# A change to a kernel

A Trainium2 kernel in Tile. Each change is traced through the code before it is run; then its result is given, and at the end why.

## The inputs

From the reference program:

~~~python
D_MODEL = 1024
BATCH = 1
SEQ = 1024
DEPTH = 1
GRID_W = 64
CTX_LEN = 256
HEAD_DIM = 128
N_Q_HEADS = 8
N_KV_HEADS = 2
Q_PER_KV = N_Q_HEADS // N_KV_HEADS
Q_BLOCK = 128
ROPE_THETA = 10000.0
GLA_HEADS = 4
GLA_DK = D_MODEL // (2 * GLA_HEADS)
GLA_DV = D_MODEL // GLA_HEADS
GLA_GATE_RANK = 16
GLA_GATE_NORM = 16.0
GLA_CHUNK = 64
D_FF = 4 * D_MODEL
EPS = 1e-6
IN_SIZES = (
    N_KV_HEADS * HEAD_DIM,
    N_KV_HEADS * HEAD_DIM,
    GLA_HEADS * GLA_DK,
    GLA_HEADS * GLA_DV,
    GLA_GATE_RANK,
    GLA_GATE_RANK,
    N_Q_HEADS * HEAD_DIM,
    GLA_HEADS * GLA_DK,
    GLA_HEADS * GLA_DV,
    D_MODEL,
    D_MODEL,
)
N_CTX_GROUPS = 6
D_IN = int(sum(IN_SIZES))
IN_OFFSETS = tuple(int(o) for o in np.cumsum(IN_SIZES)[:-1])
CTX_COLS = int(sum(IN_SIZES[:N_CTX_GROUPS]))
kernel_name = 'hybrid_gqa_gla_dit_layer'
_drawn_inputs = setup_inputs
def setup_inputs(seed: int = 0) -> dict:
    key = jax.random.key(seed)
    ks = jax.random.split(key, 24)
    f32 = jnp.float32
    def nrm(k, shape, scale=1.0):
        return jax.random.normal(k, shape, f32) * scale
    L, D = DEPTH, D_MODEL
    return {
        'x': nrm(ks[0], (BATCH, SEQ, D)),
        'c': nrm(ks[1], (BATCH, D)),
        'ctx': nrm(ks[2], (BATCH, CTX_LEN, D)),
        'c_ctx': nrm(ks[3], (D,)),
        'w_ada': nrm(ks[4], (L, D, 6 * D), 0.5 * D ** -0.5),
        'b_ada': nrm(ks[5], (L, 6 * D), 0.02),
        'norm1': 1.0 + nrm(ks[6], (L, D), 0.02),
        'w_in': nrm(ks[7], (L, D, D_IN), D ** -0.5),
        'q_norm': 1.0 + nrm(ks[8], (L, HEAD_DIM), 0.02),
        'k_norm': 1.0 + nrm(ks[9], (L, HEAD_DIM), 0.02),
        'w_gk_fwd': nrm(ks[10], (L, GLA_GATE_RANK, GLA_HEADS * GLA_DK), GLA_GATE_RANK ** -0.5),
        'b_gk_fwd': nrm(ks[11], (L, GLA_HEADS * GLA_DK), 0.1),
        'w_gk_bwd': nrm(ks[12], (L, GLA_GATE_RANK, GLA_HEADS * GLA_DK), GLA_GATE_RANK ** -0.5),
        'b_gk_bwd': nrm(ks[13], (L, GLA_HEADS * GLA_DK), 0.1),
        'gla_norm': 1.0 + nrm(ks[14], (L, GLA_DV), 0.02),
        'w_br_attn': nrm(ks[15], (L, N_Q_HEADS * HEAD_DIM, D), (N_Q_HEADS * HEAD_DIM) ** -0.5),
        'w_br_gla': nrm(ks[16], (L, GLA_HEADS * GLA_DV, D), (GLA_HEADS * GLA_DV) ** -0.5),
        'w_out': nrm(ks[17], (L, D, D), D ** -0.5),
        'norm2': 1.0 + nrm(ks[18], (L, D), 0.02),
        'w_mlp1': nrm(ks[19], (L, D, D_FF), D ** -0.5),
        'w_mlp2': nrm(ks[20], (L, D_FF, D), D_FF ** -0.5),
    }
def setup_inputs(seed=0):
    import zlib
    import numpy as np
    out = dict(_drawn_inputs(seed))
    spreads = {}
    factors = {'ctx': 5.289,
     'c_ctx': 4.573,
     'norm1': 8.0,
     'q_norm': 32.884,
     'k_norm': 29.904,
     'w_gk_fwd': 3.789,
     'b_gk_fwd': 8.0,
     'w_gk_bwd': 4.127,
     'b_gk_bwd': 8.0,
     'gla_norm': 21.574,
     'norm2': 17.989}
    for name, (base, spread) in spreads.items():
        noise = np.random.default_rng([zlib.crc32(name.encode()), seed]).standard_normal(out[name].shape)
        drawn = base * np.exp(spread * noise) if base else spread * noise
        out[name] = jnp.asarray(drawn.astype(out[name].dtype))
    for name, factor in factors.items():
        out[name] = (out[name] * factor).astype(out[name].dtype)
    return out
~~~

## The kernel

This version passes the check below. Parts that the changes do not touch are left out, as marked.

~~~python
from contextlib import ExitStack
import concourse.bass as bass
import concourse.tile as tile
from concourse import mybir
from concourse.masks import make_identity
F32 = mybir.dt.float32
F32R = mybir.dt.float32r
I32 = mybir.dt.int32
U8 = mybir.dt.uint8
AF = mybir.ActivationFunctionType
ALU = mybir.AluOpType
AX = mybir.AxisListType
PSUM = bass.MemoryType.PSUM
DRAM = bass.MemoryType.DRAM
P = 128
T = 1024
TC = 256
D = 1024
KT = D // P
NT = T // P
HD = 128
DFF = 4096
EPS = 1e-6
# ... lines 24 to 32 stand in the diff
def merge(main, filler, n_main):
    tot = sum(n for n, _ in filler)
    done_m = done_f = 0
    alive = True
    for n, g in filler:
        for _ in g():
            done_f += 1
            while alive and done_m * tot < done_f * n_main:
                try:
                    next(main)
# ... lines 43 to 45 left out
    run_all(main)
def along(filler, extra, n):
    def g():
        for i, _ in enumerate(filler[1]()):
            if i < n:
                next(extra, None)
            yield
    return filler[0], g
class Layer:
    def __init__(self, ctx, tc, a, out, dbg=None):
        self.ctx, self.tc, self.nc, self.a, self.out = ctx, tc, tc.nc, a, out
# ... lines 57 to 63 stand in the diff
        self.n += 1
        return f"{s}_{self.n}"
    def S(self, dt=F32, shape=(P, 1024)):
        return self.sp.tile(list(shape), dt, tag="S", name=self.nm("S"), bufs=NS)
    def G(self, dt=F32, shape=(P, 1024)):
        return self.sp.tile(list(shape), dt, tag="G", name=self.nm("G"), bufs=NG)
    def t(self, tag, shape, dt=F32, bufs=2):
        return self.sp.tile(list(shape), dt, tag=tag, name=self.nm(tag), bufs=bufs)
    def m1(self, dt=F32, shape=(P, 256)):
        return self.t("m1", shape, dt, bufs=10)
    def ty(self):
        return self.t("ty", (P, 16), bufs=14)
    def m2(self, dt=F32, shape=(P, 512)):
        return self.t("m2", shape, dt, bufs=6)
    def ps(self, tag, shape=(P, 512)):
        tag = self.ptag.get(tag, tag)
        return self.pp.tile(list(shape), F32, tag=tag, name=self.nm(tag), bufs=self.pbufs[tag])
    def psum_phase(self, name, bufs):
        self.pbufs = bufs
        self.ptag = {}
        return self.tc.tile_pool(name=name, bufs=1, space=PSUM)
# ... lines 85 to 87 left out
    def move(self, dst, src):
        self.nc.sync.dma_start(dst.bitcast(F32), src.bitcast(F32))
    def rsqrt(self, x, n):
        nc = self.nc
        y = self.ty()
        u = self.ty()
        y, u = y[:, :n], u[:, :n]
        yi = y.bitcast(I32)
        nc.vector.tensor_scalar(yi, x.bitcast(I32), 1, None, op0=ALU.logical_shift_right)
        nc.vector.tensor_scalar(yi, yi, -1, 0x5F3759DF, op0=ALU.mult, op1=ALU.add)
        for _ in range(5):
            nc.vector.tensor_tensor(u, y, y, op=ALU.mult)
            nc.vector.scalar_tensor_tensor(u, u, -0.5, x, op0=ALU.mult, op1=ALU.mult)
            nc.vector.scalar_tensor_tensor(y, u, 1.5, y, op0=ALU.add, op1=ALU.mult)
        return y
    def load_w(self, *srcs):
        w, load = self.begin_w(*srcs)
        for i in range(2):
            load(i)
        return w
    def begin_w(self, *srcs):
        nc = self.nc
        na, nb = srcs[0].shape[1], sum(x.shape[2] for x in srcs)
        hi = self.t("whi", (P, na, nb), F32R)
        lo = self.t("wlo", (P, na, nb), F32R)
        def load(i):
            s = slice(i * na // 2, (i + 1) * na // 2)
            raw = self.t("wraw", (P, na // 2, nb), bufs=2)
            b = 0
            for x in srcs:
                nc.sync.dma_start(raw[:, :, b:b + x.shape[2]], x[:, s, :])
                b += x.shape[2]
            nc.scalar.copy(hi[:, s, :], raw)
            self.lo_engine.tensor_tensor(lo[:, s, :], raw, hi[:, s, :].bitcast(F32), op=ALU.subtract)
        return (hi, lo), load
    def w_in_cols(self, *c0):
        n = 256 // len(c0)
        return [self.a["w_in"][:, c:c + n].rearrange("(k p) c -> p k c", p=P) for c in c0]
    def w_in_chunk(self, *c0):
        return self.load_w(*self.w_in_cols(*c0))
    def mm3(self, out, lh, ll, rh, rl, first, last):
        nc = self.nc
        nc.tensor.matmul(out, lh, rh, start=first, stop=False)
        nc.tensor.matmul(out, lh, rl, start=False, stop=False)
        nc.tensor.matmul(out, ll, rh, start=False, stop=last)
    def fm(self, w, c0, acts, out, ks=range(KT)):
        for k in ks:
            ah, al = acts[k]
            self.mm3(out, w[0][:, k, c0:c0 + P], w[1][:, k, c0:c0 + P], ah, al, k == 0, k == len(acts) - 1)
    def tm(self, w, acts, out):
        for k, (ah, al) in enumerate(acts):
            self.mm3(out, ah, al, w[0][:, k, :], w[1][:, k, :], k == 0, k == len(acts) - 1)
    def hilo(self, hi, lo, src):
        self.nc.scalar.copy(hi, src)
        self.nc.vector.tensor_tensor(lo, src, hi.bitcast(F32), op=ALU.subtract)
    def hx(self, t0, n):
        return [(h[:, t0:t0 + n], l[:, t0:t0 + n]) for h, l in self.hxT]
    def hc(self, t0, n):
        return [(self.hcT[0][k // 4][:, k % 4, t0:t0 + n], self.hcT[1][k // 4][:, k % 4, t0:t0 + n]) for k in range(KT)]
    def constants(self):
        nc, cp = self.nc, self.cp
        self.vec = cp.tile([P, NV], F32, name="vec")
        nc.sync.dma_start(self.vec, self.a["vecs"])
        self.ident = cp.tile([P, P], F32, name="ident")
        make_identity(nc, self.ident)
        self.ones = cp.tile([P, P], F32, name="ones")
        nc.vector.memset(self.ones, 1.0)
        self.reset = cp.tile([P, T], U8, name="reset")
        nc.vector.memset(self.reset, 1)
        nc.vector.memset(self.reset.rearrange("p (c t) -> p c t", t=P)[:, :, 0:1], 0)
    def prologue(self):
        nc, a, vec = self.nc, self.a, self.vec
# ... lines 160 to 164 left out
        w_ada = a["w_ada"].rearrange("r (j c) -> r j c", c=D)
# ... lines 166 to 173 left out
        sc = vec[:, V_C:V_C + 16]
        th = self.cp.tile([P, 16], F32, name="th")
        nc.scalar.activation(th, sc, AF.Tanh, scale=0.5)
        nc.vector.tensor_scalar(th, th, 0.5, 0.5, op0=ALU.mult, op1=ALU.add)
# ... lines 178 to 182 left out
        ssq = self.S()
        for k in range(KT):
            if k == 0:
                nc.scalar.activation(ssq, xt[0], AF.Square)
            else:
                sq = self.S()
                nc.scalar.activation(sq, xt[k], AF.Square)
                nc.vector.tensor_tensor(ssq, ssq, sq, op=ALU.add)
        rs, after = self.token_rstd(ssq)
# ... lines 192 to 233 left out
        with self.tc.issue_after(after.ins):
            rb, after = self.on_all(rs)
# ... lines 236 to 246 left out
        def product(k, j):
            w, c, t = (w0, w1)[j // 4], (j // 2 % 2) * P, j % 2 * 512
            h, l = self.hxT[k]
            self.mm3(p[j], w[0][:, k, c:c + P], w[1][:, k, c:c + P], h[:, t:t + 512], l[:, t:t + 512], k == 0, k == KT - 1)
# ... lines 251 to 266 left out
        cn, sink = self.context_norm(), self.gate_sink(0, 0)
# ... lines 268 to 284 left out
    def token_rstd(self, ssq):
        nc = self.nc
        n = ssq.shape[1] // P
        pss = self.ps("a")
        for i in range(n):
            after = nc.tensor.matmul(pss[:, i:i + 1], ssq[:, i * P:(i + 1) * P], self.ones[:, 0:1], start=True, stop=True)
        ms = self.ty()[:, :n]
        nc.vector.tensor_scalar(ms, pss[:, :n], 1.0 / D, EPS, op0=ALU.mult, op1=ALU.add)
        return self.rsqrt(ms, n), after
    def on_all(self, rs):
        nc = self.nc
        rb = []
        for i in range(rs.shape[1]):
            if i % 4 == 0:
                rb.append(self.ps("a"))
            after = nc.tensor.transpose(rb[-1][:, (i % 4) * P:(i % 4 + 1) * P], rs[:, i:i + 1].broadcast_to([P, P]), self.ident)
        return rb, after
# ... lines 302 to 314 left out
        rs, _ = self.token_rstd(ssc)
        rb, _ = self.on_all(rs)
# ... lines 317 to 326 left out
        raw = self.m1(shape=(P, 2, P))
# ... lines 328 to 331 left out
        hi, lo = self.m1(F32R, (P, 2, P)), self.m1(F32R, (P, 2, P))
        nc.scalar.copy(hi, raw)
        nc.gpsimd.tensor_tensor(lo, raw, hi.bitcast(F32), op=ALU.subtract)
# ... lines 335 to 337 left out
        raw = self.m1(shape=(P, KT, 32))
# ... lines 339 to 371 left out
        for s, _ in todo:
# ... lines 373 to 433 left out
        sq = self.m2(shape=(P, 4, HD))
        nc.scalar.activation(sq, kx, AF.Square)
        ss = self.ty()[:, :4]
        nc.vector.tensor_reduce(ss, sq, axis=AX.X, op=ALU.add)
# ... lines 438 to 460 left out
        for cb in range(2):
            yield from self.fm_block(w, cb, sink)
    def fm_block(self, w, cb, sink):
        for th in range(2):
# ... lines 465 to 501 left out
        def sink(cb, th, p):
            if th == 0:
                s[0] = self.S()
            v = s[0][:, th * 512:(th + 1) * 512]
            self.nc.scalar.activation(v, p, AF.Tanh, scale=0.5)
            if th == 1:
                self.nc.gpsimd.tensor_scalar(s[0], s[0], 0.5, 0.5, op0=ALU.mult, op1=ALU.add)
                self.nc.sync.dma_start(self.sg[which][2 * c + cb], s[0])
# ... lines 510 to 519 left out
        A, Ab = self.G(), self.m1(shape=(P, NT, 32))
# ... lines 521 to 612 left out
        ss = self.ty()[:, :NT]
# ... lines 614 to 640 left out
    def proj_go(self, h):
        nc = self.nc
        def g():
# ... lines 644 to 646 left out
            def finish():
# ... lines 648 to 652 left out
                for f in range(2):
                    if tp % 2 == 0:
                        gt[f] = (self.m2(F32R), self.m2(F32R))
                    hi, lo = (x[:, (tp % 2) * 256:(tp % 2 + 1) * 256] for x in gt[f])
                    src = pt[:, f * 256:(f + 1) * 256]
# ... lines 658 to 662 left out
            def sink(tp, p):
                if pend:
                    finish()
                th = self.m2(shape=(P, 2, 256))
                pv = p.rearrange("p (a d) -> p a d", d=256)
                nc.scalar.activation(th, pv, AF.Tanh, scale=0.5)
                nc.vector.scalar_tensor_tensor(th, th, 1.0, pv, op0=ALU.add, op1=ALU.mult)
                for i in range(2):
                    c = 2 * tp + i
                    nc.vector.scalar_tensor_tensor(th[:, i, :], o[c // 4][:, c % 4, :], r[:, c:c + 1], th[:, i, :], op0=ALU.mult, op1=ALU.mult)
                pend.append((tp, th))
# ... lines 674 to 677 left out
    def proj_v(self):
        def g():
            vx = [(self.G(F32R, (P, 4, 256)), self.G(F32R, (P, 4, 256))) for _ in range(2)]
            def sink(tp, p):
                hi, lo = (x[:, 2 * (tp % 2):2 * (tp % 2) + 2, :] for x in vx[tp // 2])
                self.hilo(hi, lo, p.rearrange("p (a d) -> p a d", d=256))
                if tp % 2:
                    for j in range(2):
                        self.move(self.vD[tp // 2][j], vx[tp // 2][j])
            yield from self.proj_tm(C_AV, sink)
        return (8, g)
    def rope_tables(self):
        nc, a = self.nc, self.a
        cs = [self.G(shape=(P, NT, HD)) for _ in range(2)]
# ... lines 692 to 703 left out
    def proj_qk(self, c0, rt, done):
# ... lines 705 to 710 left out
        def tail():
            ss = self.ty()
            y = []
            for i in range(2):
                sq = self.G(shape=(P, 8, HD))
# ... lines 716 to 720 left out
            for i in range(2):
                xh = x[i].rearrange("p a (h d) -> p (a h) d", d=HD)
# ... lines 723 to 736 left out
            for h in range(2):
                hi, lo = self.G(F32R), self.G(F32R)
# ... lines 739 to 746 left out
    def proj_k(self):
        def done(h, hi, lo):
            for j, t in enumerate((hi, lo)):
                self.move(self.kD[j][h], t)
        return self.proj_qk(C_AK, self.rt[1], done)
    def proj_q(self, c):
        def done(h, hi, lo):
            for j, t in enumerate((hi, lo)):
                self.move(self.qT[j][2 * c + h], t)
        return self.proj_qk(C_AQ + c * 256, self.rt[0], done)
    def in_projection(self):
        nc = self.nc
        with self.psum_phase("pin", {"g": 4, "a": 4}) as self.pp:
            self.lo_engine = nc.gpsimd
            self.gk, self.gq, self.gv, self.o, self.orstd, self.wg = {}, {}, {}, {}, {}, {}
            w1, sink = self.prologue()
# ... lines 763 to 782 left out
    def kv_load(self, kv):
        new = self.S if kv else self.G
        K = [new(F32R), new(F32R)]
        V = [new(F32R, (P, NT, HD)), new(F32R, (P, NT, HD))]
        for j in range(2):
            self.move(K[j], self.kD[j][kv])
        for j in range(2):
            for i in range(2):
                self.move(V[j][:, 4 * i:4 * i + 4, :], self.vD[i][j][:, :, kv * HD:(kv + 1) * HD])
        return K, V
    def q_load(self, kv, qb):
        q = [self.m2(F32R, (P, 4, P)) for _ in range(2)]
        for j in range(2):
            self.move(q[j], self.qT[j][4 * kv:4 * kv + 4, :, qb * P:(qb + 1) * P].rearrange("h d t -> d h t"))
        return q
    def attention_loads(self):
        self.q0 = self.q_load(0, 0)
        self.kvs = [self.kv_load(0), None]
        self.kc, self.vc = self.S(F32R, (P, 2, 512)), self.S(F32R, (P, 2, 512))
        self.move(self.kc, self.kcD)
        self.move(self.vc, self.vcD)
    def attention(self, tail, gate):
        nc = self.nc
        with self.psum_phase("pat", {"s": 2, "sc": 1, "b": 3}) as self.pp:
# ... lines 807 to 813 stand in the diff
                st["sum"] = self.ty()[:, :8].rearrange("p (h s) -> p h s", s=2)
                st["P"] = []
                nb = self.ty()[:, :4]
                mx = self.ty()[:, :12]
                for h in range(4):
                    main, cx = smain[h % 2], scx[:, (h % 2) * 256:(h % 2 + 1) * 256]
                    for o in (0, 512):
                        d = main[:, o:o + 512]
                        self.mm3(d, q[0][:, h, :], q[1][:, h, :], K[0][:, o:o + 512], K[1][:, o:o + 512], True, True)
                        nc.vector.tensor_reduce(mx[:, 3 * h + o // 512:3 * h + o // 512 + 1], d, axis=AX.X, op=ALU.max)
                        yield
                    d = cx
                    self.mm3(d, q[0][:, h, :], q[1][:, h, :], kc[:, 0, kv * TC:(kv + 1) * TC], kc[:, 1, kv * TC:(kv + 1) * TC], True, True)
                    nc.vector.tensor_reduce(mx[:, 3 * h + 2:3 * h + 3], d, axis=AX.X, op=ALU.max)
                    nc.vector.tensor_reduce(nb[:, h:h + 1], mx[:, 3 * h:3 * h + 3], axis=AX.X, op=ALU.max, negate=True)
                    st["todo"].append((h, nb, main, cx))
                    yield
            def exponentials(st):
                h, nb, main, cx = st["todo"].pop(0)
                pm, pc = self.G(), self.m1()
# ... lines 834 to 836 left out
            def transposed(st, kt):
                pt = self.ps("b")
                for h, (pm, pc) in enumerate(st["P"]):
                    src = pm[:, kt * P:(kt + 1) * P] if kt < NT else pc[:, (kt - NT) * P:(kt - NT + 1) * P]
# ... lines 841 to 844 left out
            def reciprocals(st):
                r = self.ty()[:, :4]
                nc.vector.tensor_tensor(r, st["sum"][:, :, 0], st["sum"][:, :, 1], op=ALU.add)
                nc.vector.reciprocal(r, r)
                pt = self.ps("b")
                for h in range(4):
                    nc.tensor.transpose(pt[:, h * P:(h + 1) * P], r[:, h:h + 1].broadcast_to([P, P]), self.ident)
                st["r"] = self.m2()
                nc.scalar.copy(st["r"], pt)
            def values(kv, qb, st, kt):
                if kt == 0:
                    st["pv"] = self.ps("b")
                V = st["V"]
                if kt < NT:
                    vh, vl = V[0][:, kt, :], V[1][:, kt, :]
                else:
                    vh, vl = (vc4[:, j, kt - NT, kv * HD:(kv + 1) * HD] for j in range(2))
                pT = st.pop(kt)
                self.mm3(st["pv"], vh, vl, pT[:, 0, :], pT[:, 1, :], kt == 0, kt == NT + 1)
                if kt < NT + 1:
                    return
# ... lines 866 to 879 stand in the diff
                kv, qb = blocks[n]
                return {"todo": [], "K": kvs[kv][0], "V": kvs[kv][1], "q": self.q_load(kv, qb) if n else self.q0}
            st = start(0)
            def first():
                for _ in scores(0, st):
                    if st["todo"]:
                        exponentials(st)
                    next(tail, None)
                    yield
                run_all(tail)
            self.lo_engine = nc.vector
            merge(first(), [gate], 12)
            self.lo_engine = nc.gpsimd
            late = []
            for n, (kv, qb) in enumerate(blocks):
                nxt, sg = None, iter(())
                if n == 4:
                    kvs[1] = self.kv_load(1)
                if n + 1 < len(blocks):
                    nxt = start(n + 1)
                    sg = scores(blocks[n + 1][0], nxt)
                done = 0
# ... lines 902 to 917 left out
    def modulation(self):
        nc, a = self.nc, self.a
        for v in range(4):
            accs = []
            for j in range(4):
                c0 = (2 + v) * D + j * 256
                acc = self.m1()
                for i in range(4):
                    raw = self.m2(shape=(P, 2, 256))
                    nc.sync.dma_start(raw, a["w_ada"][i * 256:(i + 1) * 256, c0:c0 + 256].rearrange("(k p) c -> p k c", p=P))
                    for k in range(2):
                        sk = self.silu[:, 2 * i + k, 0:1]
                        if i == 0 and k == 0:
                            nc.vector.tensor_scalar(acc, raw[:, k, :], sk, None, op0=ALU.mult)
                        else:
                            nc.vector.scalar_tensor_tensor(acc, raw[:, k, :], sk, acc, op0=ALU.mult, op1=ALU.add)
                accs.append(acc)
                yield
            yield
            p = self.ps("a")[:, :256]
            for j in range(4):
                nc.tensor.matmul(p[32 * j:32 * j + 32, :], self.ones[:, 0:32], accs[j], start=True, stop=True, tile_position=(0, 32 * j))
            row = self.m1()
# ... lines 941 to 1109 stand in the diff
        self.glaT = [d("gla_hi", [KT, P, T], F32R), d("gla_lo", [KT, P, T], F32R)]
        self.modD = d("mod", [4, D], F32)
        self.kcD, self.vcD = d("kc", [P, 2, 512], F32R), d("vc", [P, 2, 512], F32R)
# ... lines 1113 to 1118 stand in the diff
        self.lmask = cp.tile([P, 5, 32], U8, name="lmask")
        lm = self.m1(shape=(P, 5, 32))
        nc.sync.dma_start(lm, a["lmask"])
        nc.gpsimd.tensor_copy(self.lmask, lm)
        self.ident2 = cp.tile([P, 32], F32, name="ident2")
        nc.sync.dma_start(self.ident2, a["ident2"])
        self.gnh = cp.tile([P, 2], F32, name="gnh")
        nc.vector.tensor_scalar(self.gnh, self.vec[:, V_GN:V_GN + 2], 0.5, None, op0=ALU.mult)
        self.gq_b = cp.tile([P, HD], F32, name="gq_b")
        self.gk_b = cp.tile([P, HD], F32, name="gk_b")
        nc.gpsimd.dma_start(self.gq_b, a["q_norm"].broadcast_to([P, HD]))
        nc.gpsimd.dma_start(self.gk_b, a["k_norm"].broadcast_to([P, HD]))
        nc.gpsimd.tensor_scalar(self.gq_b, self.gq_b, HD ** -0.5, None, op0=ALU.mult)
# ... lines 1132 to 1140 stand in the diff
_INS = ['x', 'c', 'ctx', 'c_ctx', 'w_ada', 'b_ada', 'norm1', 'w_in', 'q_norm', 'k_norm', 'w_gk_fwd', 'b_gk_fwd', 'w_gk_bwd', 'b_gk_bwd',
        'gla_norm', 'w_br_attn', 'w_br_gla', 'w_out', 'norm2', 'w_mlp1', 'w_mlp2']
def host_arrays(inputs):
    import numpy as np
# ... lines 1145 to 1156 stand in the diff
    cos, sin = np.cos(ang), np.sin(ang)
    arr['rope_cos'] = np.stack([cos, cos], axis=2).reshape(T, HD)
    arr['rope_sin'] = np.stack([-sin, sin], axis=2).reshape(T, HD)
    r, s = np.arange(P)[:, None] % 32, np.arange(32)
    arr['lmask'] = np.stack([(r // (2 * m) == s // (2 * m)) & (r // m != s // m) for m in LEVELS[:5]], axis=1).astype(np.float32)
    arr['ident2'] = (2.0 * (r == s)).astype(np.float32)
    return {n: np.ascontiguousarray(v) for n, v in arr.items()}
def kernel(**inputs):
    import numpy as np
    import concourse.bacc as bacc
    from concourse.bass_utils import run_bass_kernel_spmd
# ... lines 1168 to 1175 stand in the diff
~~~

## The check

Each version is built for the chip and then run in the instruction-level simulator with its race detector on. The run must end, and the outputs must be finite and agree with the reference within bounds. A version can fail by a data race, a semaphore race, a deadlock, NaN or inf, wrong values, a read of memory that it has not written, or a refusal by the build. The simulator fills memory that was never written with NaN and refuses most reads of bytes that still belong to an earlier tile. Tile gives a tile its slot at its first write; tiles of one tag take their slots in the order in which the code first writes them, while other ready work may be reordered; a deadlock over slots is found when the kernel is built.

## Change 1, to the kernel above

~~~diff
--- before.py
+++ after.py
@@ -24,9 +24,10 @@
 C_AK, C_AV, C_GK, C_GV, C_LR = 0, 256, 512, 1024, 2048
 C_AQ, C_GQ, C_GO, C_GA, C_GG = 2080, 3104, 3616, 4640, 5664
 LEVELS = (16, 8, 4, 2, 1, 64, 32)
-V_C, V_CC, V_SH1, V_SC1, V_N1, V_N2, V_SH2, V_SC2, V_BF, V_BB, V_GN = 0, 8, 16, 24, 32, 40, 48, 56, 64, 68, 72
-NV = 74
+V_C, V_CC, V_SH1, V_SC1, V_N1, V_N2, V_SH2, V_SC2, V_BF, V_BB, V_GN, V_GT = 0, 8, 16, 24, 32, 40, 48, 56, 64, 68, 72, 74
+NV = 90
 NS, NG = 19, 16
+NU, NW, NM = 31, 8, 9
 def run_all(g):
     for _ in g:
         pass
@@ -57,7 +58,6 @@
         self.dbg = dbg or {}
         e = ctx.enter_context
         self.cp = e(tc.tile_pool(name="cp", bufs=1))
-        self.sp = e(tc.tile_pool(name="sp", bufs=2))
         self.dp = e(tc.tile_pool(name="dp", bufs=1, space=DRAM))
         self.n = 0
     def nm(self, s):
@@ -807,7 +807,6 @@
             self.ptag = {"g": "b", "a": "b"}
             smain, scx = [self.ps("s", (P, 1024)) for _ in range(2)], self.ps("sc")
             kc, vc = self.kc, self.vc
-            self.at = [[None, None] for _ in range(4)]
             vc4 = vc.rearrange("p j (t d) -> p j t d", d=256)
             def scores(kv, st):
                 K, q = st["K"], st["q"]
@@ -866,14 +865,10 @@
                 rb = st["r"]
                 nc.vector.tensor_tensor(rb, st["pv"], rb, op=ALU.mult)
                 rv = rb.rearrange("p (h t) -> p h t", t=P)
-                th, t0 = qb // 4, (qb % 4) * P
-                for i in range(2):
-                    hp = 2 * kv + i
-                    if qb % 4 == 0:
-                        new = self.G if kv and th else self.S
-                        self.at[hp][th] = (new(F32R, (P, 2, 512)), new(F32R, (P, 2, 512)))
-                    hi, lo = (x[:, :, t0:t0 + P] for x in self.at[hp][th])
-                    self.hilo(hi, lo, rv[:, 2 * i:2 * i + 2, :])
+                at = self.S(F32R, (P, 2, 4, P))
+                self.hilo(at[:, 0], at[:, 1], rv)
+                for j in range(2):
+                    self.move(self.atT[j][4 * kv:4 * kv + 4, :, qb * P:(qb + 1) * P].rearrange("h d t -> d h t"), at[:, j])
             blocks = [(kv, qb) for kv in range(2) for qb in range(NT)]
             kvs = self.kvs
             def start(n):
@@ -941,169 +936,250 @@
             nc.scalar.copy(row, p)
             nc.sync.dma_start(self.modD[v].rearrange("(j c) -> j c", j=4), row[0:P:32, :])
             yield
-    def hl(self, tag):
-        return (self.S if tag == "S" else self.G)(F32R, (P, 2, 512))
-    def w_rows(self, name, c0):
-        return self.load_w(self.a[name][:, c0:c0 + 256].rearrange("(k p) c -> p k c", p=P))
+    def U(self, dt=F32R, shape=(P, 2, 512)):
+        return self.t("U", shape, dt, bufs=NU)
+    def m(self, dt=F32, shape=(P, 512)):
+        return self.t("m", shape, dt, bufs=NM)
+    def raw_weights(self, src):
+        raw = self.t("R", src.shape, bufs=2)
+        self.nc.sync.dma_start(raw, src)
+        return raw
+    def split(self, v, engine=None):
+        w = self.t("W", (P, 2, 512), F32R, bufs=NW)
+        hi, lo = w[:, 0, :], w[:, 1, :]
+        if len(v.shape) == 3:
+            hi, lo = (x.rearrange("p (a b) -> p a b", b=v.shape[2]) for x in (hi, lo))
+        elif len(v.shape) == 4:
+            hi, lo = (x.rearrange("p (a b c) -> p a b c", b=v.shape[2], c=v.shape[3]) for x in (hi, lo))
+        self.nc.scalar.copy(hi, v)
+        (engine or self.nc.vector).tensor_tensor(lo, v, hi.bitcast(F32), op=ALU.subtract)
+        return w
+    def wcols(self, name, c0):
+        return self.a[name][:, c0:c0 + 256].rearrange("(k p) c -> p k c", p=P)
+    def product(self, out, w, x, n, first, last, at=lambda j: j * P):
+        for j in range(n):
+            c = at(j)
+            xh, xl = x(j)
+            self.mm3(out, w[:, 0, c:c + P], w[:, 1, c:c + P], xh, xl, first and j == 0, last and j == n - 1)
+    def plain(self, name, c, x, sink):
+        raw = self.raw_weights(self.wcols(name, c * 256))
+        w = [[self.split(raw[:, 4 * h:4 * h + 4, s * P:(s + 1) * P]) for h in range(2)] for s in range(2)]
+        for s, th in ((0, 0), (1, 0), (0, 1), (1, 1)):
+            p = self.ps("g")
+            for h in range(2):
+                self.product(p, w[s][h], lambda j: x(4 * h + j, th), 4, h == 0, h == 1)
+            sink(2 * c + s, th, p)
+    def operand(self, src):
+        x = []
+        for k in range(KT):
+            t = [self.U(F32R, (P, T)) for _ in range(2)]
+            for j in range(2):
+                self.move(t[j], src[j][k])
+            x.append(t)
+        return lambda k, th: tuple(v[:, th * 512:(th + 1) * 512] for v in x[k])
     def merge_branches(self):
         nc = self.nc
-        yA = []
+        self.y = y = [None] * KT
+        gl = self.operand(self.glaT)
+        def first(b, th, p):
+            if th == 0 and y[b] is None:
+                y[b] = self.U(F32, (P, T))
+                nc.sync.dma_start(y[b], self.sg[1][b])
+            v = y[b][:, th * 512:(th + 1) * 512]
+            nc.vector.tensor_tensor(v, v, p, op=ALU.mult)
         for c in range(4):
-            w = self.w_rows("w_br_attn", c * 256)
-            for cb in range(2):
-                g = self.G()
-                nc.sync.dma_start(g, self.sg[0][2 * c + cb])
-                for th in range(2):
-                    p = self.ps("g")
-                    self.fm(w, cb * P, [(self.at[h // 2][th][0][:, h % 2, :], self.at[h // 2][th][1][:, h % 2, :]) for h in range(8)], p)
-                    v = g[:, th * 512:(th + 1) * 512]
-                    nc.vector.tensor_tensor(v, v, p, op=ALU.mult)
-                yA.append(g)
-        gl = []
-        for k in range(KT):
-            t = [self.G(F32R), self.G(F32R)] if k == 4 else [self.S(F32R), self.S(F32R)]
-            for j in range(2):
-                self.move(t[j], self.glaT[j][k])
-            gl.append(t)
-        self.y = [[None, None] for _ in range(KT)]
-        n = 0
+            self.plain("w_br_gla", c, gl, first)
+        at = self.operand(self.atT)
+        g = {}
+        def second(b, th, p):
+            s = slice(th * 512, (th + 1) * 512)
+            if th == 0:
+                g[b] = self.U(F32, (P, T))
+                nc.sync.dma_start(g[b], self.sg[0][b])
+            v = g[b][:, s]
+            nc.vector.tensor_tensor(v, v, p, op=ALU.mult)
+            nc.vector.tensor_tensor(y[b][:, s], y[b][:, s], v, op=ALU.add)
         for c in range(4):
-            w = self.w_rows("w_br_gla", c * 256)
-            for cb in range(2):
-                b = 2 * c + cb
-                g = self.S()
-                nc.sync.dma_start(g, self.sg[1][b])
-                for th in range(2):
-                    s = slice(th * 512, (th + 1) * 512)
-                    p = self.ps("g")
-                    self.fm(w, cb * P, [(h[:, s], l[:, s]) for h, l in gl], p)
-                    nc.vector.tensor_tensor(g[:, s], g[:, s], p, op=ALU.mult)
-                    nc.vector.tensor_tensor(g[:, s], g[:, s], yA[b][:, s], op=ALU.add)
-                    y = self.hl("S" if n < 3 else "G")
-                    n += 1
-                    self.hilo(y[:, 0, :], y[:, 1, :], g[:, s])
-                    self.y[b][th] = y
+            self.plain("w_br_attn", c, at, second)
     def load_mod(self):
         nc, vec = self.nc, self.vec
-        self.gt = [self.S(), None]
-        nc.sync.dma_start(self.gt[0], self.modD[0:1, :].broadcast_to([P, D]))
-        for i in range(2):
-            bt = self.m2()
-            nc.sync.dma_start(bt, self.a["b_gt"][0:1, i * 512:(i + 1) * 512].broadcast_to([P, 512]))
-            v = self.gt[0][:, i * 512:(i + 1) * 512]
-            nc.gpsimd.tensor_tensor(v, v, bt, op=ALU.add)
-        self.ab2 = self.cp.tile([P, 2, KT], F32, name="ab2")
-        sh, sc = self.ab2[:, 1, :], self.ab2[:, 0, :]
-        nc.sync.dma_start(sh, self.modD[1].rearrange("(k p) -> p k", p=P))
-        nc.sync.dma_start(sc, self.modD[2].rearrange("(k p) -> p k", p=P))
-        nc.vector.tensor_tensor(sh, sh, vec[:, V_SH2:V_SH2 + 8], op=ALU.add)
-        nc.vector.tensor_tensor(sc, sc, vec[:, V_SC2:V_SC2 + 8], op=ALU.add)
-        nc.vector.scalar_tensor_tensor(sc, sc, 1.0, vec[:, V_N2:V_N2 + 8], op0=ALU.add, op1=ALU.mult)
-    def load_gt2(self):
-        nc = self.nc
-        self.gt[1] = self.S()
-        nc.sync.dma_start(self.gt[1], self.modD[3:4, :].broadcast_to([P, D]))
-        for i in range(2):
-            bt = self.m2()
-            nc.sync.dma_start(bt, self.a["b_gt"][1:2, i * 512:(i + 1) * 512].broadcast_to([P, 512]))
-            v = self.gt[1][:, i * 512:(i + 1) * 512]
-            nc.gpsimd.tensor_tensor(v, v, bt, op=ALU.add)
+        self.mc = mc = self.cp.tile([P, 4, KT], F32, name="mc")
+        for v in range(4):
+            nc.sync.dma_start(mc[:, v, :], self.modD[v].rearrange("(k p) -> p k", p=P))
+        for v, o in ((0, V_GT), (1, V_SH2), (2, V_SC2), (3, V_GT + 8)):
+            nc.vector.tensor_tensor(mc[:, v, :], mc[:, v, :], vec[:, o:o + 8], op=ALU.add)
+        nc.vector.scalar_tensor_tensor(mc[:, 2, :], mc[:, 2, :], 1.0, vec[:, V_N2:V_N2 + 8], op0=ALU.add, op1=ALU.mult)
     def out_projection(self):
-        nc = self.nc
-        self.load_mod()
-        self.x1 = []
-        for t in range(NT):
-            x = self.G() if t < 3 else self.S()
-            nc.sync.dma_start(x, self.a["x"][t * P:(t + 1) * P, :])
-            self.x1.append(x)
-        self.h2 = [[None, None] for _ in range(KT)]
+        nc, mc = self.nc, self.mc
+        yh = {}
+        for k in range(KT):
+            for th in range(2):
+                yh[k, th] = self.U()
+                self.hilo(yh[k, th][:, 0, :], yh[k, th][:, 1, :], self.y[k][:, th * 512:(th + 1) * 512])
+        x = [None] * KT
+        ssq = [self.m(), self.m()]
+        self.B = [[None] * 4 for _ in range(7)]
+        def sink(b, th, p):
+            if x[b] is None:
+                x[b] = self.U(F32, (P, T))
+                nc.sync.dma_start(x[b], self.a["xT"][b * P:(b + 1) * P, :])
+            s = slice(th * 512, (th + 1) * 512)
+            v = x[b][:, s]
+            nc.vector.scalar_tensor_tensor(v, p, mc[:, 0, b:b + 1], v, op0=ALU.mult, op1=ALU.add)
+            nc.sync.dma_start(self.xD[b, :, s], v)
+            if b == 0:
+                nc.scalar.activation(ssq[th], v, AF.Square)
+            else:
+                sq = self.m()
+                nc.scalar.activation(sq, v, AF.Square)
+                nc.vector.tensor_tensor(ssq[th], ssq[th], sq, op=ALU.add)
+            if b == KT - 1:
+                self.norm2(th, ssq[th], x)
         for c in range(4):
-            w = self.w_rows("w_out", c * 256)
-            cs = slice(c * 256, (c + 1) * 256)
-            for t in range(NT):
-                th, t0 = t // 4, (t % 4) * P
-                p = self.ps("g")[:, :256]
-                self.tm(w, [(self.y[k][th][:, 0, t0:t0 + P], self.y[k][th][:, 1, t0:t0 + P]) for k in range(KT)], p)
-                u = self.m1()
-                nc.vector.tensor_tensor(u, p, self.gt[0][:, cs], op=ALU.mult)
-                nc.vector.tensor_tensor(self.x1[t][:, cs], self.x1[t][:, cs], u, op=ALU.add)
-                if c == 3:
-                    if t % 4 == 0:
-                        ss = self.ty()[:, :8].rearrange("p (t s) -> p t s", s=2)
-                    for i in range(2):
-                        z = self.m2()
-                        nc.scalar.activation(z, self.x1[t][:, i * 512:(i + 1) * 512], AF.Square, accum_out=ss[:, t % 4, i:i + 1])
-                    if t % 4 == 3:
-                        self.norm2(th, ss)
-        self.load_gt2()
-    def norm2(self, th, ss):
-        nc = self.nc
-        ms = self.ty()[:, :4]
-        nc.vector.tensor_tensor(ms, ss[:, :, 0], ss[:, :, 1], op=ALU.add)
-        nc.vector.tensor_scalar(ms, ms, 1.0 / D, EPS, op0=ALU.mult, op1=ALU.add)
-        r = self.rsqrt(ms, 4)
-        p = self.ps("a")
-        for i in range(4):
-            nc.tensor.transpose(p[:, i * P:(i + 1) * P], r[:, i:i + 1].broadcast_to([P, P]), self.ident)
-        rb = self.m2()
-        nc.scalar.copy(rb, p)
-        for k in range(KT):
-            p = self.ps("a")
-            for i in range(4):
-                nc.tensor.transpose(p[:, i * P:(i + 1) * P], self.x1[4 * th + i][:, k * P:(k + 1) * P], self.ident)
-            z = self.m2()
-            nc.vector.tensor_tensor(z, p, rb, op=ALU.mult)
-            nc.scalar.activation(z, z, AF.Identity, scale=self.ab2[:, 0, k:k + 1], bias=self.ab2[:, 1, k:k + 1])
-            h = self.hl("S" if th == 0 or k < 2 else "G")
-            self.hilo(h[:, 0, :], h[:, 1, :], z)
-            self.h2[k][th] = h
-    def mlp1(self, b):
-        nc = self.nc
-        w = self.w_rows("w_mlp1", b * 256)
-        u = [[None, None], [None, None]]
-        for th in range(2):
-            for cb in range(2):
-                p = self.ps("g")
-                self.fm(w, cb * P, [(self.h2[k][th][:, 0, :], self.h2[k][th][:, 1, :]) for k in range(KT)], p)
-                r = self.m2()
-                nc.scalar.activation(r, p, AF.Relu)
-                t = self.hl("S" if cb == th == 0 else "G")
-                nc.scalar.activation(t[:, 0, :], r, AF.Square)
-                nc.vector.tensor_tensor(r, r, r, op=ALU.mult)
-                nc.vector.tensor_tensor(t[:, 1, :], r, t[:, 0, :].bitcast(F32), op=ALU.subtract)
-                u[cb][th] = t
-        return u
-    def mlp2_weights(self, b):
-        nc = self.nc
-        hi = self.t("whi", (P, 2, 1024), F32R)
-        lo = self.t("wlo", (P, 2, 1024), F32R)
-        for i in range(2):
-            raw = self.t("wraw", (P, 1024), bufs=2)
-            nc.sync.dma_start(raw, self.a["w_mlp2"][b * 256 + i * P:b * 256 + (i + 1) * P, :])
-            nc.gpsimd.tensor_tensor(raw, raw, self.gt[1], op=ALU.mult)
-            nc.scalar.copy(hi[:, i, :], raw)
-            nc.gpsimd.tensor_tensor(lo[:, i, :], raw, hi[:, i, :].bitcast(F32), op=ALU.subtract)
-        return hi, lo
-    def mlp2(self, w, u, last):
-        nc = self.nc
-        for t in range(NT):
-            th, t0 = t // 4, (t % 4) * P
-            for nh in range(2):
-                s = slice(nh * 512, (nh + 1) * 512)
-                p = self.ps("g")
-                for k in range(2):
-                    self.mm3(p, u[k][th][:, 0, t0:t0 + P], u[k][th][:, 1, t0:t0 + P], w[0][:, k, s], w[1][:, k, s], k == 0, k == 1)
-                nc.vector.tensor_tensor(self.x1[t][:, s], self.x1[t][:, s], p, op=ALU.add)
-                if last:
-                    nc.sync.dma_start(self.out[t * P:(t + 1) * P, s], self.x1[t][:, s])
+            self.plain("w_out", c, lambda k, th: (yh[k, th][:, 0, :], yh[k, th][:, 1, :]), sink)
+    def block(self, i, j, v):
+        b = self.U()
+        self.hilo(b[:, 0, :], b[:, 1, :], v)
+        self.B[i][j] = b
+    def norm2(self, th, ssq, x):
+        nc, mc = self.nc, self.mc
+        rs, _ = self.token_rstd(ssq)
+        rp, _ = self.on_all(rs)
+        rb = self.m()
+        nc.scalar.copy(rb, rp[0])
+        z = [t[:, th * 512:(th + 1) * 512] for t in x]
+        for k in (0, 2, 4, 6, 1, 3, 5, 7):
+            nc.vector.tensor_tensor(z[k], z[k], rb, op=ALU.mult)
+            nc.vector.tensor_scalar(z[k], z[k], mc[:, 2, k:k + 1], mc[:, 1, k:k + 1], op0=ALU.mult, op1=ALU.add)
+            if th == 0:
+                self.block(k % 2, k // 2, z[k])
+        if th == 0:
+            return
+        op = lambda a, b, o: self.plus(a, b, o)
+        z0 = [t[:, 0:512] for t in x]
+        t1 = [op(z[2 * j], z0[2 * j], ALU.subtract) for j in range(4)]
+        for j in range(4):
+            self.block(4, j, t1[j])
+        t2 = []
+        for j in range(4):
+            t2.append(op(z[2 * j + 1], t1[j], ALU.subtract))
+            self.block(5, j, t2[j])
+        for j in range(4):
+            self.block(2, j, z[2 * j + 1])
+        for j in range(4):
+            self.block(6, j, op(z[2 * j + 1], z[2 * j], ALU.subtract))
+        for j in range(4):
+            self.block(3, j, op(z0[2 * j + 1], t2[j], ALU.subtract))
+    def plus(self, a, b, o, engine=None):
+        r = self.m()
+        (engine or self.nc.vector).tensor_tensor(r, a, b, op=o)
+        return r
+    ORDER = (0, 1, 5, 4, 6, 2, 3)
+    def sums(self, blk):
+        nc = self.nc
+        a11, a12, a21, a22 = blk(0, 0), blk(1, 0), blk(0, 1), blk(1, 1)
+        q = self.t("Q", (P, 4, 512), bufs=1)
+        s = [q[:, i, :].rearrange("p (a b) -> p a b", b=a11.shape[2]) if len(a11.shape) == 3 else
+             q[:, i, :].rearrange("p (a b c) -> p a b c", b=a11.shape[2], c=a11.shape[3]) for i in range(4)]
+        tt = nc.gpsimd.tensor_tensor
+        tt(s[0], a21, a22, op=ALU.add)
+        tt(s[1], s[0], a11, op=ALU.subtract)
+        tt(s[2], a11, a21, op=ALU.subtract)
+        tt(s[3], a12, s[1], op=ALU.subtract)
+        return (a11, a12, s[3], a22, s[0], s[1], s[2])
+    def mlp1_unit(self, u):
+        nc = self.nc
+        raw = self.raw_weights(self.wcols("w_mlp1", u * 256))
+        A = self.sums(lambda kh, s: raw[:, kh::2, s * P:(s + 1) * P])
+        yield
+        bank = [self.ps("g") for _ in range(3)]
+        of = (0, 1, 2, 0, 2, 0, 0)
+        keep, out = {}, {}
+        def done(n, z):
+            r = self.m()
+            nc.scalar.activation(r, z, AF.Relu)
+            out[n] = self.m()
+            nc.scalar.activation(out[n], r, AF.Square)
+        def store(i, v):
+            nc.sync.dma_start(self.uD[u, i], v)
+        def copied(p):
+            r = self.m()
+            nc.scalar.copy(r, p)
+            return r
+        for i in self.ORDER:
+            w = self.split(A[i])
+            p = bank[of[i]]
+            self.product(p, w, lambda j: (self.B[i][j][:, 0, :], self.B[i][j][:, 1, :]), 4, i in (0, 1, 4), True)
+            if i == 0:
+                keep[11] = copied(p)
+            elif i == 1:
+                done(11, self.plus(keep[11], p, ALU.add))
+                store(0, out[11])
+            elif i == 5:
+                keep[12] = copied(p)
+            elif i == 4:
+                keep[22] = copied(p)
+            elif i == 6:
+                done(22, self.plus(keep[22], p, ALU.add))
+                store(2, out[22])
+            elif i == 2:
+                done(12, self.plus(keep[12], p, ALU.add))
+                t1 = self.plus(out[12], out[11], ALU.subtract)
+                store(4, t1)
+                t2 = self.plus(out[22], t1, ALU.subtract)
+                store(5, t2)
+                store(6, self.plus(out[22], out[12], ALU.subtract))
+            else:
+                done(21, p)
+                store(1, out[21])
+                store(3, self.plus(out[21], t2, ALU.subtract))
+            yield
+    def mlp2_chunk(self, n, x):
+        nc = self.nc
+        ub = {}
+        def load(i):
+            raw = self.U(F32, (P, 2, 512))
+            nc.sync.dma_start(raw, self.uD[2 * n:2 * n + 2, i].rearrange("j p t -> p j t"))
+            hi, lo = self.U(), self.U()
+            nc.scalar.copy(hi, raw)
+            (nc.gpsimd if i in (2, 3, 6) else nc.vector).tensor_tensor(lo, raw, hi.bitcast(F32), op=ALU.subtract)
+            ub[i] = hi, lo
+        of = (0, 1, 2, 0, 2, 0, 0)
+        to = {0: (0, 0), 1: (0, 0), 5: (0, 1), 4: (1, 1), 6: (1, 1), 2: (0, 1), 3: (1, 0)}
+        for q in range(2):
+            raw = self.raw_weights(self.a["w_mlp2"][n * 512:(n + 1) * 512, q * 512:(q + 1) * 512].rearrange("(k p) c -> p k c", p=P))
+            v = raw.rearrange("p k (r s c) -> p k r s c", r=2, s=2)
+            A = self.sums(lambda kh, s: v[:, kh::2, :, s, :])
+            bank = [[self.ps("g") for _ in range(3)] for _ in range(2)]
+            for i in self.ORDER:
+                if q == 0:
+                    load(i)
+                w = self.split(A[i])
+                for r in range(2):
+                    p = bank[r][of[i]]
+                    self.product(p, w, lambda j: (ub[i][0][:, j, :], ub[i][1][:, j, :]), 2, i in (0, 1, 4), True, lambda j: (2 * j + r) * P)
+                    s, th = to[i]
+                    b = 4 * q + 2 * r + s
+                    d = x[b][:, th * 512:(th + 1) * 512]
+                    nc.vector.scalar_tensor_tensor(d, p, self.mc[:, 3, b:b + 1], d, op0=ALU.mult, op1=ALU.add)
+                    if n == 7 and i in (1, 6, 2, 3):
+                        nc.sync.dma_start(self.out[b * P:(b + 1) * P, th * 512:(th + 1) * 512], d)
     def mlp(self):
-        nb = DFF // 256
-        u = self.mlp1(0)
-        for b in range(nb):
-            un = self.mlp1(b + 1) if b + 1 < nb else None
-            w2 = self.mlp2_weights(b)
-            self.mlp2(w2, u, b == nb - 1)
-            u = un
+        nc = self.nc
+        units = [self.mlp1_unit(u) for u in range(16)]
+        for u in (0, 1):
+            next(units[u])
+        for _ in range(7):
+            for u in (0, 1):
+                next(units[u], None)
+        for g in units:
+            run_all(g)
+        x = []
+        for b in range(KT):
+            x.append(self.U(F32, (P, T)))
+            nc.sync.dma_start(x[b], self.xD[b])
+        for n in range(8):
+            self.mlp2_chunk(n, x)
     def dram_scratch(self):
         d = lambda n, s, dt: self.dp.tile(s, dt, name=n)
         self.sg = [d("sga", [KT, P, T], F32), d("sgg", [KT, P, T], F32)]
@@ -1113,6 +1189,9 @@
         self.S0 = [d("s0f", [4, P, 256], F32), d("s0b", [4, P, 256], F32)]
         self.vD = [[d(f"v{i}{j}", [P, 4, 256], F32R) for j in "hl"] for i in range(2)]
         self.kD = [d("k_hi", [2, P, T], F32R), d("k_lo", [2, P, T], F32R)]
+        self.atT = [d("at_hi", [8, P, T], F32R), d("at_lo", [8, P, T], F32R)]
+        self.xD = d("x1", [KT, P, T], F32)
+        self.uD = d("u", [16, 7, P, 512], F32)
         self.qT = [d("q_hi", [8, P, T], F32R), d("q_lo", [8, P, T], F32R)]
     def small_constants(self):
         nc, cp, a = self.nc, self.cp, self.a
@@ -1132,9 +1211,11 @@
     def build(self):
         self.constants()
         self.dram_scratch()
-        self.small_constants()
-        self.attention(*self.in_projection())
-        with self.psum_phase("pout", {"g": 5, "a": 3}) as self.pp:
+        with self.tc.tile_pool(name="sp", bufs=2) as self.sp:
+            self.small_constants()
+            self.attention(*self.in_projection())
+        with self.tc.tile_pool(name="tl", bufs=2, reuse_waits="tile") as self.sp, self.psum_phase("pout", {"g": 6, "a": 2}) as self.pp:
+            self.load_mod()
             self.merge_branches()
             self.out_projection()
             self.mlp()
@@ -1145,12 +1226,11 @@
     i = {n: np.asarray(inputs[n]) for n in _INS}
     cols = lambda v: v.reshape(-1, P).T
     b = i['b_ada'][0]
-    arr = {n: i[n][0] for n in ('x', 'w_ada', 'w_in', 'q_norm', 'k_norm', 'w_gk_fwd', 'w_gk_bwd', 'w_br_attn', 'w_br_gla', 'w_out', 'w_mlp1', 'w_mlp2')}
+    arr = {n: i[n][0] for n in ('w_ada', 'w_in', 'q_norm', 'k_norm', 'w_gk_fwd', 'w_gk_bwd', 'w_br_attn', 'w_br_gla', 'w_out', 'w_mlp1', 'w_mlp2')}
     arr['q_norm'], arr['k_norm'] = i['q_norm'], i['k_norm']
     arr['xT'], arr['ctxT'] = i['x'][0].T, i['ctx'][0].T
     arr['vecs'] = np.concatenate([cols(i['c'][0]), cols(i['c_ctx']), cols(b[:1024]), cols(b[1024:2048]), cols(i['norm1'][0]), cols(i['norm2'][0]),
-                                  cols(b[3072:4096]), cols(b[4096:5120]), cols(i['b_gk_fwd'][0]), cols(i['b_gk_bwd'][0]), cols(i['gla_norm'][0])], axis=1)
-    arr['b_gt'] = np.stack([b[2048:3072], b[5120:6144]])
+                                  cols(b[3072:4096]), cols(b[4096:5120]), cols(i['b_gk_fwd'][0]), cols(i['b_gk_bwd'][0]), cols(i['gla_norm'][0]), cols(b[2048:3072]), cols(b[5120:6144])], axis=1)
     freqs = (10000.0 ** (-np.arange(0, 64, 2) / 64.0)).astype(np.float32)
     t = np.arange(T)
     ang = np.stack([(t // 64).astype(np.float32)[:, None] * freqs, (t % 64).astype(np.float32)[:, None] * freqs], axis=1)
@@ -1168,8 +1248,8 @@
     nc = bacc.Bacc("TRN2", target_bir_lowering=False, num_devices=1)
     arr = host_arrays(inputs)
     a = {n: nc.dram_tensor(f"in_{n}_dram", v.shape, mybir.dt.from_np(v.dtype), kind="ExternalInput").ap() for n, v in arr.items()}
-    out = nc.dram_tensor("out_0_dram", (T, D), F32, kind="ExternalOutput").ap()
+    out = nc.dram_tensor("out_0_dram", (D, T), F32, kind="ExternalOutput").ap()
     with tile.TileContext(nc) as tc, ExitStack() as ctx:
         Layer(ctx, tc, a, out).build()
     r = run_bass_kernel_spmd(nc, [{f"in_{n}_dram": v for n, v in arr.items()}], core_ids=[0])
-    return r.results[0]["out_0_dram"].reshape(1, T, D)
+    return np.ascontiguousarray(r.results[0]["out_0_dram"].T).reshape(1, T, D)
~~~

### Trace

1. The diff, hunk by hunk.
 - Constants: `V_GT`=74, `NV`=90, `NU, NW, NM = 31, 8, 9`.
 - `__init__`: pool `sp` is no longer opened there.
 - Attention: `self.at` goes. Each block writes one `S` tile (P,2,4,P) and moves it to DRAM `atT`.
 - Tail: tags `U`, `m`, `R` (2), `W`, `Q` (1) replace `S`/`G`/`whi`/`wlo`. `merge_branches` now does GLA first, then attention. `load_mod` uses `mc`. `out_projection` is feature-major, and `norm2` builds 28 blocks `B`. `mlp1_unit` and `mlp2_chunk` use seven products with PSUM tags `g` 6, `a` 2. New DRAM tiles are `atT`, `xD` and `uD`.
 - Build: `sp` is opened and closed, then `tl` is opened.
 - Host: `x` and `b_gt` are dropped, `vecs` gains 16 columns, and the output is (D,T).

2. Host columns. 8·8=64, BF 64, BB 68, GN 72, then b[2048:3072] at 74 and b[5120:6144] at 82, ending at 90. `modulation` writes rows v=0..3 from columns (2+v)·D: gate, shift, scale, gate. `load_mod` pairs them with `V_GT`, `V_SH2`, `V_SC2`, `V_GT + 8`. This agrees.

3. Space of `tl`: U 31·4096=126976, W 8·4096=32768, R 2·8192=16384, m 9·2048=18432, Q 8192, ty 896. The sum is 203648. The old `sp` by its printed tags: S 77824, G 65536, m1 10240, m2 12288, ty 896, whi+wlo 32768, wraw 8192, in all 207744. `tl` is the smaller. The `cp` pool grows by 64 (`vec`) and 64 (`mc` against `ab2`). The Trainium skill's SBUF page gives about 208 KiB usable, 212992 bytes. That leaves about 5,100 for `cp` beside `sp`, and the printed `cp` tiles come to about 3.9 KiB. Some `cp` lines may be left out, but growth is only 128 bytes. No overflow shows.

4. Attention output. `at[:, 0]` is (P,4,P) and `rv` is (P,4,P). Head 4kv+h lands in `atT[j][4*kv+h]`, columns qb·128. `operand` reads `src[j][k]` with k as the head, matching the rows `(k p)` of `w_br_attn`. All 16 blocks write before `merge_branches` reads. Every slice is covered.

5. U slots in the merge: `gl` 16, `y` 8, so 24. `at` needs 16, of which 7 slots are free at once. The rest come from `gl` tiles, whose last reads (`plain("w_br_gla", ...)`) stand earlier in the code. Then 8+16 plus a short-lived `g[b]`. It drains.

6. `out_projection` and `norm2`. At (7,0) the live U tiles are `x` 8 and `yh[.,1]` 8, and 8 blocks make 24. In the second `norm2`, `x` 8 plus blocks 8+4+4+4=20 gives 28. Is 31 exceeded by the eight that remain? `block(6,j)` comes after the last read of x[2j], and `block(3,j)` after that of x[2j+1], so the count peaks at 29. For `m`, `t1` and `t2` overlap to about 5 of 9. Both fit.

7. Algebra. A = (a11, a12, S4, a22, S1, S2, S3). B[4]=b12−b11, B[5]=b22−T1, B[2]=b22, B[6]=b22−b12, B[3]=b21−T2. Bank 0 runs P1, +P6 (i=5), +P7 (i=6), +P4' (i=3). Bank 2 runs P5, +P3. C11=P1+P2, C22=keep[22]+bank 0, C12=keep[12]+bank 2, C21=bank 0. These are right. Starts are at i in (0,1,4), the first use of each bank, and every bank is its own tile. Resuming after `stop` is harmless on the chip: the PSUM page says `last_mm` has no effect and the bits stay set.

8. `mlp2_chunk`. `to` sends bank 0 to (0,0), (0,1), (1,1), (1,0) in turn, bank 1 to (0,0), bank 2 to (1,1) and (0,1). The last contributions fall at i=1, 6, 2, 3, the same set that stores when n==7. Weight column (2j+r)·P matches the flattened (a b c). The `uD` indices match the B indices. Values are correct.

9. Slots of `Q` in `mlp`. The driver is
 `for u in (0, 1): next(units[u])`
 then seven rounds of `for u in (0, 1): next(units[u], None)`.
 The first `next` on unit 0 runs `sums`, which writes `q = self.t("Q", (P, 4, 512), bufs=1)`; call it q0. The first `next` on unit 1 runs `sums` again and makes q1. Its first write, `tt(s[0], a21, a22, op=ALU.add)`, needs the single slot, so q0 must be released. When does that happen? q0 holds S1, S2, S3, S4. Its readers are the splits of unit 0 at i=5 (S2), i=4 (S1), i=6 (S3) and i=2 (S4). None has been issued in the code yet when q1 is asked for.

10. Could the scheduler lift those splits ahead? Rounds by hand:
 - round 1: u0 i=0 and u1 i=0 read a11 from `raw`; no Q.
 - round 2: i=1 both, a12; no Q.
 - round 3: u0 i=5 reads q0 into W tile 5; u1 i=5 must read q1 into W tile 6.
 - round 4: u0 i=4 reads q0 into W tile 7, counting from this phase's first.
 The first write of W tile 6 is `self.nc.scalar.copy(hi, v)` with v = s[1] of q1. It needs q1 written, hence q0 released. Release needs W tile 7's split (u0 i=4), and later those of i=6 and i=2. Tiles of one tag are first written in code order, so tile 7 cannot be first written before tile 6. The eight W slots do not help, as this is order and not space.

11. The cycle: q1 first write → q0 release → u0 split i=4 → W order → u1 split i=5 → q1 first write. Reordering of other ready work cannot break it, since both ends are tag first writes. The `m` tag adds the same tie: `keep[12]` of unit 1 precedes `keep[22]` of unit 0. Units 2 to 15 under `run_all` run whole, one after another, and would be fine with one Q. In `mlp2_chunk` the sums for q=1 follow all splits of q=0, also fine. R has 2 slots for the two open units, and `g` has 6 for 2·3 banks. Only Q lacks its second slot. What `reuse_waits="tile"` does is not printed; by its name it concerns waits, not the slot count.

12. Weighing. Layout, algebra and DRAM scratch hold. The two interleaved units with one Q slot form a slot cycle on every schedule that keeps first writes of a tag in order, and it would be met while building, ahead of any numeric result. The forecast is a deadlock found by the build.

Verdict before the run: it deadlocks (chance of passing: 12 in 100).

### Result

The version deadlocked.

~~~text
DeadlockException: Deadlock detected!
Tile R_2008_14451 (needed by I-14452, InstDMACopy from kernel.py::945) is waiting for a slot of tag 'R' of pool 'tl' (bufs=2); all of that tag's slots are held by R_1948_14135, R_1950_14142.
Tile Q_1951_14144 (needed by I-14145, InstTensorTensor from kernel.py::1085) is waiting for a slot of tag 'Q' of pool 'tl' (bufs=1); all of that tag's slots are held by Q_1949_14137.
Tile U_2431_16669 (needed by I-16670, InstDMACopy from kernel.py::1180) is waiting for a slot of tag 'U' of pool 'tl' (bufs=31); all of that tag's slots are held by U_1894_13896, U_1895_13901, U_1896_13906, U_1897_13911, U_1898_13916, U_1899_13921, U_1900_13926, U_1901_13931, U_1916_14051, U_1917_14054, U_1918_14057, U_1919_14060, U_1921_14065, U_1923_14070, U_1925_14075, U_1927_14080, U_1928_14083, U_1929_14086, U_1930_14089, U_1931_14092, U_1933_14097, U_1935_14102, U_1937_14107, U_1939_14112, U_1941_14117, U_1943_14122, U_1945_14127, U_1947_14132, U_2428_16663, U_2429_16665, U_2430_16667.
If the tiles on a line above must be live at the same time, raise bufs= for their tag or give some of them another tag.
  line 1252, in kernel: with tile.TileContext(nc) as tc, ExitStack() as ctx:
~~~

## Why change 1 failed

Another version passed the same check. Against the failing version (the hunks that bear on the fault; 2 others are left out):

~~~diff
--- before.py
+++ after.py
@@ -1090,8 +1090,8 @@
     def mlp1_unit(self, u):
         nc = self.nc
         raw = self.raw_weights(self.wcols("w_mlp1", u * 256))
-        A = self.sums(lambda kh, s: raw[:, kh::2, s * P:(s + 1) * P])
-        yield
+        blk = lambda kh, s: raw[:, kh::2, s * P:(s + 1) * P]
+        A = blk(0, 0), blk(1, 0)
         bank = [self.ps("g") for _ in range(3)]
         of = (0, 1, 2, 0, 2, 0, 0)
         keep, out = {}, {}
@@ -1107,6 +1107,8 @@
             nc.scalar.copy(r, p)
             return r
         for i in self.ORDER:
+            if i == 5:
+                A = self.sums(blk)
             w = self.split(A[i])
             p = bank[of[i]]
             self.product(p, w, lambda j: (self.B[i][j][:, 0, :], self.B[i][j][:, 1, :]), 4, i in (0, 1, 4), True)
@@ -1167,11 +1169,8 @@
     def mlp(self):
         nc = self.nc
         units = [self.mlp1_unit(u) for u in range(16)]
-        for u in (0, 1):
+        for u in (0, 0, 1, 1):
             next(units[u])
-        for _ in range(7):
-            for u in (0, 1):
-                next(units[u], None)
         for g in units:
             run_all(g)
         x = []
~~~

`mlp1_unit` calls `self.sums(...)` before its first `yield`, and `sums` takes `q = self.t("Q", (P, 4, 512), bufs=1)`. The driver starts units 0 and 1 together, so Q_1949 is written for unit 0 and Q_1951 is asked for at once. Q_1949 is read by unit 0's splits at i=5, 4, 6 and 2.

The code takes `W` tiles in turn:
- Unit 0's i=5 split is the fifth.
- Unit 1's i=5 split is the sixth, and it reads Q_1951.
- Unit 0's i=4 split is the seventh, and it reads Q_1949.

First writes of one tag keep code order, so the seventh waits for the sixth, the sixth for Q_1951, and Q_1951 for Q_1949's release. The message names the two Q tiles. The link through `W` is likely, since it is not printed there. The rule on first-write order comes from the check's description.

The other lines are consequences. R_2008 waits because both open units hold R_1948 and R_1950. U_2431, the fourth reload of `x`, waits because 28 `B` blocks and three earlier `x` tiles fill 31 slots.

The repair takes `sums` only at `if i == 5:`, runs i=0 and i=1 of each unit without Q through `for u in (0, 0, 1, 1):`, then finishes unit 0 before unit 1 goes on. Only one Q tile is then live. This cures the cycle.

On a chip. The build stops while the instructions are being ordered, so no program exists and nothing reaches a chip.

The trace in hindsight. The forecast was right, and by the right cause. Steps 9 to 11 decided it: one Q slot, two interleaved units, and the sixth `W` tile ahead of the seventh. Recounted, `W` order, Q readers and the 203648 bytes hold.

One side claim in step 11 is false: "The `m` tag adds the same tie". The `keep[22]` copy reads a PSUM bank, not Q_1949, and the splits that release Q_1949 do not wait for it. Only the `W` order closes the cycle. Step 6's peak of 29 `U` tiles is one too high: the last read of `x[2j]` stands before the first write of the `block(6, j)` tile, so the count stays at 28. That slip does not matter against 31 slots.

Step 7's "Resuming after `stop` is harmless" rests on the PSUM page's account of the hardware. What the check says of it was left open. The build stopped on slots, so the algebra, values and PSUM groups of steps 7 and 8 are not run here.

To carry over. When generators are interleaved and each holds a tile of a `bufs=1` tag across yields, list the last readers of the first tile and check whether another tag's first-write order puts the second generator's use ahead of them.
